# A change to a kernel

A Trainium2 kernel in Tile for eight cores. Each change is traced through the code before it is run; then its result is given, and at the end why.

## The inputs

From the reference program:

~~~python
D_MODEL = 1024
BATCH = 1
SEQ = 512
DEPTH = 1
D_PLE = 256
N_ATTN_HEADS = 8
HEAD_DIM = 64
D_ATTN = N_ATTN_HEADS * HEAD_DIM
N_GMLP_GROUPS = 8
GMLP_GROUP_DIM = 64
D_GMLP = N_GMLP_GROUPS * GMLP_GROUP_DIM
D_MIX = D_ATTN + D_GMLP
D_IN_PROJ = 3 * D_ATTN + 2 * D_GMLP
D_FF = 4 * D_MODEL
MOBA_BLOCK = 256
MOBA_TOPK = 3
Q_CHUNK = 128
GMLP_CHUNK = 128
ROPE_THETA = 500000.0
ROPE_DIM = HEAD_DIM // 4
NORM_EPS = 1e-6
NEG_INF = -1e30
kernel_name = "hymba_moba_gmlp_hybrid_layer"
_drawn_inputs = setup_float32
def setup_float32(seed: int = 0) -> dict:
    key = jax.random.key(0)
    ks = jax.random.split(key, 20)
    f32 = jnp.float32
    def nrm(k, shape, scale):
        return jax.random.normal(k, shape, f32) * scale
    def gain(k, shape):
        return 1.0 + 0.05 * jax.random.normal(k, shape, f32)
    return {
        "x": jax.random.normal(ks[0], (BATCH, SEQ, D_MODEL), f32),
        "p": jax.random.normal(ks[1], (DEPTH, BATCH, SEQ, D_PLE), f32),
        "mix_pre_g": gain(ks[2], (DEPTH, D_MODEL)),
        "w_in": nrm(ks[3], (DEPTH, D_MODEL, D_IN_PROJ), D_MODEL ** -0.5),
        "gmlp_ln_g": gain(ks[4], (DEPTH, D_GMLP)),
        "gmlp_ln_b": nrm(ks[5], (DEPTH, D_GMLP), 0.02),
        "w_s": nrm(ks[6], (DEPTH, N_GMLP_GROUPS, GMLP_CHUNK, GMLP_CHUNK), GMLP_CHUNK ** -0.5),
        "b_s": 1.0 + 0.1 * jax.random.normal(ks[7], (DEPTH, N_GMLP_GROUPS, GMLP_CHUNK), f32),
        "attn_out_g": gain(ks[8], (DEPTH, D_ATTN)),
        "gmlp_out_g": gain(ks[9], (DEPTH, D_GMLP)),
        "w_o": nrm(ks[10], (DEPTH, D_MIX, D_MODEL), D_MIX ** -0.5),
        "mix_post_g": gain(ks[11], (DEPTH, D_MODEL)),
        "mlp_pre_g": gain(ks[12], (DEPTH, D_MODEL)),
        "w_up": nrm(ks[13], (DEPTH, D_MODEL, D_FF), D_MODEL ** -0.5),
        "w_down": nrm(ks[14], (DEPTH, D_FF, D_MODEL), D_FF ** -0.5),
        "mlp_post_g": gain(ks[15], (DEPTH, D_MODEL)),
        "w_ple": nrm(ks[16], (DEPTH, D_PLE, D_MODEL), D_PLE ** -0.5),
        "w_ple_gate": nrm(ks[17], (DEPTH, D_MODEL, D_MODEL), D_MODEL ** -0.5),
        "b_ple_gate": nrm(ks[18], (DEPTH, D_MODEL), 0.02),
        "ple_post_g": gain(ks[19], (DEPTH, D_MODEL)),
    }
def setup_float32(seed=0):
    import zlib
    import numpy as np
    out = dict(_drawn_inputs(seed))
    spreads = {}
    factors = {}
    for name, (base, spread) in spreads.items():
        noise = np.random.default_rng([zlib.crc32(name.encode()), seed]).standard_normal(out[name].shape)
        drawn = base * np.exp(spread * noise) if base else spread * noise
        out[name] = __import__('jax').numpy.asarray(drawn.astype(out[name].dtype))
    for name, factor in factors.items():
        out[name] = (out[name] * factor).astype(out[name].dtype)
    return out
def setup_inputs():
    return {k: jnp.asarray(v).astype(jnp.bfloat16) for k, v in setup_float32(0).items()}
~~~

## The kernel

This version passes the check below.

~~~python
import numpy as np
import ml_dtypes
from concourse import mybir
import concourse.bass as bass
F32 = mybir.dt.float32
BF = mybir.dt.bfloat16
AF = mybir.ActivationFunctionType
ALU = mybir.AluOpType
AX = mybir.AxisListType
W8 = ("core_a", "core_b", "hbm")
G8 = [list(range(8))]
EPS = 1e-6
NEG = -1e30
def input_shard_spec():
    return {
        "gmlp_ln_g": (None, W8),
        "gmlp_ln_b": (None, W8),
        "w_s": (None, W8, None, None),
        "b_s": (None, W8, None),
        "w_up": (None, None, W8),
        "w_down": (None, W8, None),
    }
def _tables():
    pos = np.arange(512, dtype=np.float32)
    half = 8
    inv = np.float32(500000.0) ** (-np.arange(half, dtype=np.float32) / np.float32(half))
    ang = pos[:, None] * inv[None, :].astype(np.float32)
    cos, sin = np.cos(ang), np.sin(ang)
    c16 = np.concatenate([cos, cos], 1).reshape(4, 128, 16).transpose(1, 0, 2)
    s16 = np.concatenate([-sin, sin], 1).reshape(4, 128, 16).transpose(1, 0, 2)
    i = np.arange(128)
    quad = (i[:, None] % 32 == i[None, :] % 32).astype(np.float32)
    f32 = np.concatenate([c16.reshape(128, 64), s16.reshape(128, 64), quad], 1).astype(np.float32)
    ident = np.eye(128, dtype=np.float32)
    cmask = np.where(i[None, :] <= i[:, None], 0.0, NEG).astype(np.float32)
    tril_t = (i[:, None] <= i[None, :]).astype(np.float32)
    sel = np.zeros((128, 2, 32), np.float32)
    for r in range(8):
        for k in range(16):
            for m in range(2):
                sel[r * 16 + k, m, m * 16 + k] = 1
    ind = np.zeros((128, 2), np.float32)
    ind[:64, 0] = 1
    ind[64:, 1] = 1
    ones = np.zeros((128, 64), np.float32)
    ones[0] = 1
    qind = np.zeros((128, 128), np.float32)
    for q in range(4):
        qind[q, q * 32:(q + 1) * 32] = 1
    b16 = np.concatenate([cmask, tril_t, sel.reshape(128, 64), ones, ind, qind], 1).astype(ml_dtypes.bfloat16)
    return f32, b16, ident.astype(ml_dtypes.bfloat16)
def kernel(tc, ins, outs):
    nc = tc.nc
    out = outs[0]
    V, S, P, T, SP = nc.vector, nc.scalar, nc.gpsimd, nc.tensor, nc.sync
    f32np, b16np, idnp = _tables()
    f32d = nc.inline_tensor(f32np, name="tab_f32")
    b16d = nc.inline_tensor(b16np, name="tab_b16")
    idd = nc.inline_tensor(idnp, name="tab_id")
    E = mybir.EngineType
    with tc.sbuf_pool(name="sb", bufs=1) as sb, tc.psum_pool(name="ps", bufs=1) as psp:
        def st(shape, dt, name, bufs=1):
            return sb.tile(shape, dt, name=name, bufs=bufs)
        def pa(shape=(128, 512), dt=F32):
            return psp.tile(list(shape), dt, name="pa", tag="pa", bufs=4)
        def pt(shape, dt=BF):
            return psp.tile(list(shape), dt, name="pt", tag="pt", bufs=2)
        def pm(shape, dt=F32):
            return psp.tile(list(shape), dt, name="pm", tag="pm", bufs=1)
        def po(shape, dt=F32):
            return psp.tile(list(shape), dt, name="po", tag="po", bufs=1)
        xs = [st([128, 1024], BF, f"x{c}") for c in range(4)]
        win = st([128, 8, 5, 64], BF, "win")
        ident_t = st([128, 128], BF, "ident")
        cb = st([128, 514], BF, "cb")
        cf = st([128, 256], F32, "cf")
        gx = st([128, 8], BF, "gx")
        gst = st([24, 128], BF, "gst")
        ws = st([128, 128], BF, "ws")
        lng = st([128, 64], BF, "lng")
        lnb = st([128, 64], BF, "lnb")
        bsr = st([1, 128], BF, "bsr")
        G4 = st([4, 4, 256], BF, "G4")
        xr = st([64, 1024], BF, "xr")
        psb = st([64, 256], BF, "psb")
        wo = st([128, 8, 1024], BF, "wo")
        wup = st([128, 8, 512], BF, "wup")
        wdn = st([128, 4, 1024], BF, "wdn")
        wple = st([128, 2, 1024], BF, "wple")
        wgt = st([128, 8, 1024], BF, "wgt")
        def load_x(eng, c):
            eng.dma_start(out=xs[c][:], in_=ins["x"][0, c * 128:(c + 1) * 128, :])
        S.dma_start(out=ident_t[:], in_=idd[:])
        load_x(SP, 0)
        S.dma_start(out=gx[:], in_=ins["mix_pre_g"][0].rearrange("(p k) -> p k", k=8))
        load_x(S, 1)
        S.preload_act_table(AF.Gelu)
        pid_s = SP.partition_id()
        w5 = ins["w_in"][0].rearrange("(p kt) (b h d) -> p (kt b) h d", p=128, b=5, h=8)
        for a, b in ((0, 3), (3, 5), (5, 7), (7, 8)):
            SP.dma_start(out=win[:, a:b].rearrange("p k b d -> p (k b) d"),
                         in_=w5[:, a * 5:b * 5, bass.ds(pid_s, 1), :].rearrange("p b o d -> p b (o d)"))
        SP.dma_start(out=cf[:], in_=f32d[:])
        load_x(SP, 2)
        SP.dma_start(out=cb[:], in_=b16d[:])
        SP.dma_start(out=ws[:], in_=ins["w_s"][0, 0])
        load_x(SP, 3)
        P.dma_start(out=lnb[:], in_=ins["gmlp_ln_b"][0:1, :].broadcast_to([128, 64]))
        P.dma_start(out=bsr[:], in_=ins["b_s"][0, 0:1, :])
        P.dma_start(out=lng[:], in_=ins["gmlp_ln_g"][0:1, :].broadcast_to([128, 64]))
        def load_misc():
            P.dma_start(out=gst[8:16, 0:64], in_=ins["attn_out_g"][0].rearrange("(k p) -> k p", p=64))
            P.dma_start(out=gst[8:16, 64:128], in_=ins["gmlp_out_g"][0].rearrange("(k p) -> k p", p=64))
            P.dma_start(out=gst[16:24, :], in_=ins["mlp_post_g"][0].rearrange("(k p) -> k p", p=128))
            P.dma_start(out=gst[0:8, :], in_=ins["mlp_pre_g"][0].rearrange("(k p) -> k p", p=128))
            for j, nm_ in enumerate(("mix_post_g", "mlp_post_g", "ple_post_g", "b_ple_gate")):
                P.dma_start(out=G4[:, j, :], in_=ins[nm_][0].rearrange("(q f) -> q f", q=4))
        wov = ins["w_o"][0].rearrange("(b r d) n -> b d r n", b=2, d=64)
        def load_wo(b, r):
            SP.dma_start(out=wo[b * 64:(b + 1) * 64, r:r + 2, :], in_=wov[b, :, r:r + 2, :])
        def load_wo2(r):
            V.memset(wo[:, r:r + 2, 0:1], 0.0)
            load_wo(0, r)
            load_wo(1, r)
        def load_xr():
            V.memset(xr[:, 0:1], 0.0)
            for i in range(2):
                SP.dma_start(out=xr[i * 32:(i + 1) * 32, :], in_=ins["x"][0, bass.ds(pid_s * 32 + i * 256, 32), :])
        wupv = ins["w_up"][0].rearrange("(k p) n -> p k n", p=128)
        wdnv = ins["w_down"][0].rearrange("(k p) n -> p k n", p=128)
        wgtv = ins["w_ple_gate"][0].rearrange("(k p) n -> p k n", p=128)
        def load_wup(k):
            V.memset(wup[:, k:k + 2, 0:1], 0.0)
            SP.dma_start(out=wup[:, k:k + 2, :], in_=wupv[:, k:k + 2, :])
        def load_wdn(f):
            V.memset(wdn[:, f, 0:1], 0.0)
            SP.dma_start(out=wdn[:, f, :], in_=wdnv[:, f, :])
        def load_psb():
            for i in range(2):
                SP.dma_start(out=psb[i * 32:(i + 1) * 32, :], in_=ins["p"][0, 0, bass.ds(pid_s * 32 + i * 256, 32), :])
        def load_ple():
            V.memset(wple[:, :, 0:1], 0.0)
            for k in range(2):
                SP.dma_start(out=wple[:, k, :], in_=ins["w_ple"][0, k * 128:(k + 1) * 128, :])
        def load_wgt(k):
            V.memset(wgt[:, k, 0:1], 0.0)
            SP.dma_start(out=wgt[:, k, :], in_=wgtv[:, k, :])
        wz = st([128, 512], BF, "wz")
        V.memset(wz[:], 0.5)
        ident = ident_t[:]
        cmask = cb[:, 0:128]
        trilt = cb[:, 128:256]
        sel = cb[:, 256:320].rearrange("p (m c) -> p m c", m=2)
        ones1 = cb[0:1, 320:384]
        ind = cb[:, 384:386]
        qind = cb[0:4, 386:514]
        C16 = cf[:, 0:64].rearrange("p (c o d) -> p c o d", c=4, o=1)
        S16 = cf[:, 64:128].rearrange("p (c o d) -> p c o d", c=4, o=1)
        quad = cf[:, 128:256]
        nhalf = st([128, 4], F32, "nhalf")
        V.memset(nhalf[:], -0.5)
        H = range(2)
        st_src = [st([128, 2, 6], F32, f"st_src{i}") for i in H]
        st_all = [st([128, 8, 2, 6], F32, f"st_all{i}") for i in H]
        mixT = [st([128, 256], BF, f"mixT{i}") for i in H]
        mixA = [st([128, 8, 32], BF, f"mixA{i}") for i in H]
        hTm = [st([128, 8, 32], BF, f"hTm{i}") for i in H]
        hTa = [st([128, 8, 8, 32], BF, f"hTa{i}") for i in H]
        part = [st([128, 1024], BF, f"part{m}") for m in range(4)]
        pall = [st([128, 1024], BF, f"pall{m}") for m in range(4)]
        ob = [st([128, 256], BF, f"ob{i}") for i in H]
        oall = [st([128, 8, 256], BF, f"oall{i}") for i in H]
        opieces = {0: ((0, 128),), 1: tuple((q * 32, q * 32 + 32) for q in range(4))}
        so = [t[:] for t in st_all + mixA + hTa + pall] + [oall[i][a:b] for i in H for a, b in opieces[i]]
        with tc.collective(replica_groups=G8, shared_outs=so, sems=len(so)) as cc, \
                tc.manual_schedule(engines={E.PE, E.DVE, E.Activation}):
            sem_it = iter(cc.sems)
            def bcast(dst, src, **kw):
                sm = next(sem_it)
                inc = cc.remote_dma_broadcast_einops(dst, src, remote_sem=sm, **kw)
                return sm, inc
            def warm(n, wp=None):
                if wp is None:
                    wp = pa()[:]
                for _ in range(n):
                    T.matmul(wp, lhsT=wz[:, 0:wp.shape[0]], rhs=wz[:, 0:wp.shape[1]], start=True, stop=True)
            def v2(name, w=1, dt=F32):
                return [st([128, w], dt, f"{name}{i}") for i in H]
            ssx = v2("ssx", 2)
            ms = v2("ms", 2)
            rx = v2("rx", 2)
            A = [st([128, 2, 320], BF, f"A{i}") for i in H]
            qkT = [st([64, 2, 256], BF, f"qkT{i}") for i in H]
            uT = [st([128, 256], BF, f"uT{i}") for i in H]
            xT = [st([128, 8, 128], BF, f"xT{c}") for c in range(4)]
            gT = st([128, 24], F32, "gT")
            pj = {}
            tpx = {}
            def x_sq(c, eng):
                jk = st([128, 1024], BF, "jk", bufs=2)
                acc = ssx[c // 2][:, c % 2:c % 2 + 1]
                if eng is S:
                    S.activation(jk[:], xs[c][:], AF.Square, accum_out=acc)
                else:
                    eng.scalar_tensor_tensor(jk[:], xs[c][:], 1.0, xs[c][:], ALU.mult, ALU.mult, accum_out=acc)
            def x_tr(c):
                tpx[c] = pt([128, 8, 128]) if c < 2 else pa([128, 8, 128], BF)
                for k in range(8):
                    T.transpose(tpx[c][:, k, :], xs[c][:].rearrange("s (p k) -> s k p", k=8)[:, k, :], ident)
            def x_cp(c, a=0, b=8):
                if c >= 2:
                    V.tensor_copy(xT[c][:, a:b, :], tpx[c][:, a:b, :])
                    return
                V.tensor_tensor(xT[c][:, a:b, :], tpx[c][:, a:b, :],
                                gx[:, a:b].rearrange("p (k o) -> p k o", o=1).broadcast_to([128, b - a, 128]), ALU.mult)
            gxf = st([128, 8], F32, "gxf")
            win2 = st([128, 8, 320], BF, "win2")
            def fold(k):
                V.tensor_scalar(win2[:, k, :], win[:, k].rearrange("p b d -> p (b d)"), gxf[:, k:k + 1], None, ALU.mult)
            def x_r(i):
                V.tensor_scalar(ms[i][:], ssx[i][:], 1.0 / 1024, EPS, ALU.mult, ALU.add)
                P.tensor_tensor(rx[i][:], ms[i][:], nhalf[:, 0:2], ALU.pow)
            def x_r1(c):
                i, j = c // 2, slice(c % 2, c % 2 + 1)
                V.tensor_scalar(ms[i][:, j], ssx[i][:, j], 1.0 / 1024, EPS, ALU.mult, ALU.add)
                P.tensor_tensor(rx[i][:, j], ms[i][:, j], nhalf[:, 0:1], ALU.pow)
            def proj(ks, cs):
                for k in ks:
                    for c in cs:
                        T.matmul(pj[c][:], lhsT=xT[c][:, k, :], rhs=win[:, k].rearrange("p b d -> p (b d)") if c < 2 else win2[:, k, :],
                                 start=(k == 0), stop=(k == 7))
            def evac(c):
                if c >= 2:
                    S.activation(A[c // 2][:, c % 2, 0:192], pj[c][:, 0:192], AF.Copy, scale=rx[c // 2][:, c % 2:c % 2 + 1])
                    return
                V.tensor_scalar(A[c // 2][:, c % 2, 0:192], pj[c][:, 0:192], rx[c // 2][:, c % 2:c % 2 + 1], None, ALU.mult)
            def gelu(c):
                S.activation(A[c // 2][:, c % 2, 192:320], pj[c][:, 192:320], AF.Gelu, scale=rx[c // 2][:, c % 2:c % 2 + 1])
            rp = {}
            def rope(i):
                qk = A[i][:, :, 0:128].rearrange("p c (b d) -> p c b d", b=2)
                t1 = st([128, 2, 2, 16], F32, "t1", bufs=2)
                t2 = st([128, 2, 2, 16], F32, "t2", bufs=2)
                cs = slice(2 * i, 2 * i + 2)
                V.tensor_tensor(t1[:], qk[:, :, :, 0:16], C16[:, cs].broadcast_to([128, 2, 2, 16]), ALU.mult)
                V.tensor_tensor(t2[:, :, :, 0:8], qk[:, :, :, 8:16], S16[:, cs, :, 0:8].broadcast_to([128, 2, 2, 8]), ALU.mult)
                V.tensor_tensor(t2[:, :, :, 8:16], qk[:, :, :, 0:8], S16[:, cs, :, 8:16].broadcast_to([128, 2, 2, 8]), ALU.mult)
                rp[i] = (qk, t1, t2)
            def rope_b(i):
                qk, t1, t2 = rp[i]
                V.tensor_tensor(qk[:, :, :, 0:16], t1[:], t2[:], ALU.add)
            def stats(i):
                for j in H:
                    V.bn_stats(st_src[i][:, j, :], A[i][:, j, 256:320])
                sm, inc = bcast(st_all[i][:].rearrange("p r c s -> p r (c s)"), st_src[i][:].rearrange("p c s -> p (c s)"),
                                repeat="R p f -> S p R f")
                cc.wait_inc(sm, inc, acquire=[st_all[i][:]])
            qkp = {}
            def qk_tr(i):
                qps = pt([64, 2, 2, 128])
                for j in H:
                    for b in H:
                        T.transpose(qps[:, b, j, :], A[i][:, j, b * 64:(b + 1) * 64], ident)
                qkp[i] = qps
            def qk_cp(i):
                qps = qkp[i]
                V.tensor_scalar(qkT[i][:, 0, :], qps[:, 0].rearrange("p j d -> p (j d)"), 0.125, None, ALU.mult)
                V.tensor_copy(qkT[i][:, 1, :], qps[:, 1].rearrange("p j d -> p (j d)"))
            for i in H:
                V.memset(uT[i][0:64, :], 1.0)
            utp = {}
            def u_tr(i):
                ups = pt([128, 2, 128])
                for j in H:
                    T.transpose(ups[64:128, j, :], A[i][:, j, 192:256], ident)
                utp[i] = ups
            def u_cp(i):
                S.copy(uT[i][64:128, :], utp[i][64:128].rearrange("p j d -> p (j d)"))
            sps = {}
            def scores(c):
                sp = sps[c] = pa()
                qT = qkT[c // 2][:, 0, (c % 2) * 128:(c % 2 + 1) * 128]
                lo = 0
                if c >= 2:
                    T.matmul(sp[:, 0:256], lhsT=qT, rhs=qkT[0][:, 1, :], start=True, stop=False)
                    lo = 256
                n = (c + 1) * 128
                T.matmul(sp[:, lo:n], lhsT=qT, rhs=qkT[c // 2][:, 1, 0:n - lo], start=(c < 2), stop=False)
                T.matmul(sp[:, c * 128:n], lhsT=ident, rhs=cmask, start=False, stop=True)
            prs = [st([128, 512], BF, f"pr{c}") for c in range(4)]
            pTs = [st([128, 4, 128], BF, f"pT{c}") for c in range(4)]
            nms = [st([128, 1], F32, f"nms{c}") for c in range(4)]
            rss = [st([128, 1], F32, f"rss{c}") for c in range(4)]
            ris = [st([128, 1], F32, f"ris{c}") for c in range(4)]
            def mx(c):
                V.tensor_reduce(nms[c][:], sps[c][:, 0:(c + 1) * 128], AX.X, ALU.max, negate=True)
            def ex(c):
                n = (c + 1) * 128
                S.activation(prs[c][:, 0:n], sps[c][:, 0:n], AF.Exp, bias=nms[c][:, 0:1], accum_out=rss[c][:])
            def psc(c, eng):
                n = (c + 1) * 128
                V.reciprocal(ris[c][:], rss[c][:])
                eng.tensor_scalar(prs[c][:, 0:n], prs[c][:, 0:n], ris[c][:, 0:1], None, ALU.mult)
            def ptr(c, cp):
                pps = pt([128, 4, 128])
                for k in range(c + 1):
                    T.transpose(pps[:, k, :], prs[c][:, k * 128:(k + 1) * 128], ident)
                cp(pTs[c][:, 0:c + 1, :], pps[:, 0:c + 1, :])
            psM = {}
            wsT = st([128, 128], BF, "wsT")
            def ws_prep():
                wsT_ps = pt([128, 128])
                T.transpose(wsT_ps[:], ws[:], ident)
                V.tensor_tensor(wsT[:], wsT_ps[:], trilt, ALU.mult)
            def g_bias(i):
                psM[i] = po([128, 256])
                w2 = wsT[:].rearrange("p (o t) -> p o t", o=1).broadcast_to([128, 2, 128])
                b2 = bsr[:].rearrange("p (o t) -> p o t", o=1).broadcast_to([1, 2, 128])
                T.matmul(psM[i][64:128, :], lhsT=lnb[:], rhs=w2, start=True, stop=False)
                T.matmul(psM[i][64:128, :], lhsT=ones1, rhs=b2, start=False, stop=False)
            def pv(c):
                j = c % 2
                for k in range(c + 1):
                    T.matmul(psM[c // 2][0:64, j * 128:(j + 1) * 128], lhsT=A[k // 2][:, k % 2, 128:192], rhs=pTs[c][:, k, :], start=(k == 0), stop=(k == c))
            mv = [st([128, 2, 2], F32, f"mv{i}") for i in H]
            lv, rl = v2("lv", 2), v2("rl", 2)
            vn = [st([128, 2, 64], BF, f"vn{i}") for i in H]
            vg = [st([128, 2, 64], BF, f"vg{i}") for i in H]
            def aggr(i):
                for j in H:
                    V.bn_aggr(mv[i][:, j, :], st_all[i][:, :, j, :])
                V.tensor_scalar(lv[i][:], mv[i][:, :, 1], EPS, None, ALU.add)
                P.tensor_tensor(rl[i][:], lv[i][:], nhalf[:, 0:2], ALU.pow)
            def ln_apply(i):
                for j in H:
                    V.tensor_scalar(vn[i][:, j, :], A[i][:, j, 256:320], mv[i][:, j, 0:1], rl[i][:, j:j + 1], ALU.subtract, ALU.mult)
                V.tensor_tensor(vg[i][:], vn[i][:], lng[:].rearrange("p (o d) -> p o d", o=1).broadcast_to([128, 2, 64]), ALU.mult)
            def g_mm(i):
                for j in H:
                    T.matmul(psM[i][64:128, j * 128:(j + 1) * 128], lhsT=vg[i][:, j, :], rhs=wsT[:], start=False, stop=(j == 1))
            def mix_out(i):
                V.tensor_tensor(mixT[i][:], psM[i][:], uT[i][:], ALU.mult)
                sm, inc = bcast(mixA[i][:], mixT[i][:].rearrange("p (s f) -> p s f", s=8), rearrange="R p S f -> S p R f")
                cc.wait_inc(sm, inc, acquire=[mixA[i][:]])
            grow = [st([128, 256], F32, f"grow{j}") for j in range(3)]
            xmy = v2("xmy", 256)
            def gains():
                gT_ps2 = pt([128, 24])
                T.transpose(gT_ps2[:], gst[:], ident[0:24, 0:24])
                S.copy(gT[:], gT_ps2[:])
            def rows(j, alloc=pa):
                if j < 3:
                    gp = alloc([128, 256], F32)
                    T.matmul(gp[:], lhsT=qind, rhs=G4[:, j, :], start=True, stop=True)
                    S.copy(grow[j][:], gp[:])
                else:
                    i = j - 3
                    xp = alloc([128, 256], F32)
                    for q in range(4):
                        T.matmul(xp[q * 32:(q + 1) * 32, :], lhsT=ident[0:64, i * 32:(i + 1) * 32], rhs=xr[:, q * 256:(q + 1) * 256],
                                 start=True, stop=True)
                    S.copy(xmy[i][:], xp[:])
            mixG = [st([128, 8, 32], BF, f"mixG{i}") for i in H]
            sq = [st([128, 8, 32], BF, f"sq{i}") for i in H]
            mrag, rag = v2("mrag", 2), v2("rag", 2)
            psA, psB = {}, {}
            o1, o, og, h1 = v2("o1_", 256), v2("o_", 256), v2("og_", 256), v2("h1_", 256)
            h1b = v2("h1b_", 256, BF)
            h1T = [st([128, 8, 32], BF, f"h1T{i}") for i in H]
            ss1, m1, r1 = v2("ss1_"), v2("m1_"), v2("r1_")
            ss2, t2_, e2 = v2("ss2_"), v2("tt2_"), v2("e2_")
            jq = st([128, 256], BF, "jq")
            jv = st([128, 256], BF, "jv")
            def quad_sum(ss):
                pp = pm([128, 1])
                T.matmul(pp[:], lhsT=quad, rhs=ss, start=True, stop=True)
                return pp
            htp = {}
            def wo_a(i):
                if i == 0:
                    V.tensor_tensor(sq[i][:], mixA[i][:], mixA[i][:], ALU.mult)
                else:
                    S.activation(sq[i][:], mixA[i][:], AF.Square)
                V.tensor_tensor(mixG[i][:], mixA[i][:], gT[:, 8:16].rearrange("p (r o) -> p r o", o=1).broadcast_to([128, 8, 32]), ALU.mult)
            def wo_stat(i):
                rps = pm([128, 2])
                for r in range(8):
                    for q in range(4):
                        T.matmul(rps[q * 32:(q + 1) * 32, :], lhsT=sq[i][:, r, :], rhs=ind, start=(r == 0), stop=(r == 7))
                V.tensor_scalar(mrag[i][:], rps[:], 1.0 / 512, EPS, ALU.mult, ALU.add)
                P.tensor_tensor(rag[i][:], mrag[i][:], nhalf[:, 0:2], ALU.pow)
            def wo_mm(i):
                psA[i], psB[i] = pa([128, 256]), pa([128, 256])
                for r in range(8):
                    for q in range(4):
                        for b, ps in ((0, psA[i]), (1, psB[i])):
                            T.matmul(ps[q * 32:(q + 1) * 32, :], lhsT=mixG[i][b * 64:(b + 1) * 64, r, :],
                                     rhs=wo[b * 64:(b + 1) * 64, r, q * 256:(q + 1) * 256], start=(r == 0), stop=(r == 7))
            def wo_b(i):
                S.activation(o1[i][:], psA[i][:], AF.Copy, scale=rag[i][:, 0:1])
                V.scalar_tensor_tensor(o[i][:], psB[i][:], rag[i][:, 1:2], o1[i][:], ALU.mult, ALU.add)
                V.scalar_tensor_tensor(jv[:], o[i][:], 1.0, o[i][:], ALU.mult, ALU.mult, accum_out=ss1[i][:])
                P.tensor_tensor(og[i][:], o[i][:], grow[0][:], ALU.mult)
            def wo_c(i):
                pp = quad_sum(ss1[i][:])
                V.tensor_scalar(m1[i][:], pp[:], 1.0 / 1024, EPS, ALU.mult, ALU.add)
                P.tensor_tensor(r1[i][:], m1[i][:], nhalf[:, 0:1], ALU.pow)
            def wo_d1(i):
                V.scalar_tensor_tensor(h1b[i][:], og[i][:], r1[i][:, 0:1], xmy[i][:], ALU.mult, ALU.add)
                hps = pt([128, 2, 4, 32])
                for j in range(2):
                    T.transpose(hps[:, j].rearrange("p q i -> p (q i)"), h1b[i][:, j * 128:(j + 1) * 128], ident)
                htp[i] = hps
            def wo_d2(i):
                hps = htp[i]
                V.tensor_tensor(hTm[i][:].rearrange("p (q j) i -> p q j i", j=2), hps[:].rearrange("p j q i -> p q j i"),
                                gT[:, 0:8].rearrange("p (q j o) -> p q j o", q=4, o=1).broadcast_to([128, 4, 2, 32]), ALU.mult)
                S.copy(h1T[i][:].rearrange("p (q j) i -> p q j i", j=2), hps[:].rearrange("p j q i -> p q j i"))
                sm, inc = bcast(hTa[i][:].rearrange("p r k i -> p r (k i)"), hTm[i][:].rearrange("p k i -> p (k i)"), repeat="R p f -> S p R f")
                cc.wait_inc(sm, inc, acquire=[hTa[i][:]])
            def h1_a(i):
                V.scalar_tensor_tensor(h1[i][:], og[i][:], r1[i][:, 0:1], xmy[i][:], ALU.mult, ALU.add)
                V.scalar_tensor_tensor(jv[:], h1[i][:], 1.0, h1[i][:], ALU.mult, ALU.mult, accum_out=ss2[i][:])
            def h1_b(i):
                pp = quad_sum(ss2[i][:])
                V.tensor_scalar(t2_[i][:], pp[:], 1.0 / 1024, EPS, ALU.mult, ALU.add)
                V.scalar_tensor_tensor(e2[i][:], t2_[i][:], EPS, t2_[i][:], ALU.mult, ALU.mult)
            ple = v2("ple_", 256)
            pTt = st([128, 2, 64], BF, "pTt")
            ffT = st([128, 4, 4, 8, 16], BF, "ffT")
            def ple_tr():
                ppt = pt([128, 2, 64])
                for k in range(2):
                    T.transpose(ppt[:, k, :], psb[:, k * 128:(k + 1) * 128], ident[0:64, 0:64])
                V.tensor_copy(pTt[:], ppt[:])
            def ple_proj(i):
                plp = pa([128, 256])
                for k in range(2):
                    for q in range(4):
                        T.matmul(plp[q * 32:(q + 1) * 32, :], lhsT=pTt[:, k, i * 32:(i + 1) * 32], rhs=wple[:, k, q * 256:(q + 1) * 256],
                                 start=(k == 0), stop=(k == 1))
                S.activation(ple[i][:], plp[:], AF.Copy, scale=0.5)
            upp = {}
            def up_mm(i, f):
                ups = pa([128, 256])
                for k in range(8):
                    T.matmul(ups[:], lhsT=wup[:, k, f * 128:(f + 1) * 128], rhs=hTa[i][:, :, k, :], start=(k == 0), stop=(k == 7))
                upp[(i, f)] = ups
            def up_ev(i, f):
                ups = upp[(i, f)]
                rl1 = st([128, 256], F32, "relu", bufs=2)
                S.activation(rl1[:], ups[:], AF.Relu)
                rv = rl1[:].rearrange("p (r m k) -> p m r k", r=8, m=2)
                V.tensor_tensor(ffT[:, f, i * 2:i * 2 + 2], rv, rv, ALU.mult)
            def up(i, f):
                up_mm(i, f)
                up_ev(i, f)
            def down(m, h):
                dn = pa()
                for f in range(4):
                    T.matmul(dn[:], lhsT=ffT[:, f, m].rearrange("p r k -> p (r k)"),
                             rhs=wdn[:, f, h * 512:(h + 1) * 512], start=(f == 0), stop=(f == 3))
                (V.tensor_copy if h == 0 else S.copy)(part[m][:, h * 512:(h + 1) * 512], dn[:])
            def send(m):
                sm, inc = bcast(pall[m][:], part[m][:], rearrange="R (S i) f -> S (R i) f")
                cc.wait_inc(sm, inc, acquire=[pall[m][:]])
            yps, zps, yTp, zcp = {}, {}, {}, {}
            yg, h2, th, t4, tg = v2("yg_", 256), v2("h2_", 256), v2("th_", 256), v2("t4_", 256), v2("tg_", 256)
            zh, zc = v2("zh_", 256), v2("zc_", 256)
            yT = [st([128, 8, 32], BF, f"yT{i}") for i in H]
            ss3, m3, s3, ss4, m4, r4 = v2("ss3_"), v2("m3_"), v2("s3_"), v2("ss4_"), v2("m4_"), v2("r4_")
            def gate_mm(zp, lT, first, ks=range(8)):
                for k in ks:
                    for q in range(4):
                        T.matmul(zp[q * 32:(q + 1) * 32, :], lhsT=lT[:, k, :], rhs=wgt[:, k, q * 256:(q + 1) * 256],
                                 start=(first and k == 0), stop=(k == 7))
            def z_h(i):
                zp = pa([128, 256])
                T.matmul(zp[:], lhsT=qind, rhs=G4[:, 3, :], start=True, stop=False)
                gate_mm(zp, h1T[i], False)
                S.copy(zh[i][:], zp[:])
            def y_tr(i, mm):
                if mm == 0:
                    yTp[i] = po([128, 8, 32])
                    yps[i] = pt([128, 256], F32)
                for k in range(8):
                    T.matmul(yTp[i][:, k, mm * 16:(mm + 1) * 16], lhsT=pall[i * 2 + mm][:, k * 128:(k + 1) * 128],
                             rhs=sel[:, mm, mm * 16:(mm + 1) * 16], start=True, stop=True)
            def y_row(i, mm):
                for q in range(4):
                    T.matmul(yps[i][q * 32:(q + 1) * 32, :], lhsT=sel[:, mm, :], rhs=pall[i * 2 + mm][:, q * 256:(q + 1) * 256],
                             start=(mm == 0), stop=(mm == 1))
            def y_ev(i):
                V.tensor_tensor(yT[i][:], yTp[i][:], gT[:, 16:24].rearrange("p (k o) -> p k o", o=1).broadcast_to([128, 8, 32]), ALU.mult)
            def y_gate(i, ks=range(8)):
                if 0 in ks:
                    zcp[i] = pa([128, 256])
                gate_mm(zcp[i], yT[i], True, ks)
            def y_sq(i):
                S.activation(jq[:], yps[i][:], AF.Square, accum_out=ss3[i][:])
            def y_norm(i):
                pp = quad_sum(ss3[i][:])
                V.tensor_scalar(m3[i][:], pp[:], 1.0 / 1024, e2[i][:, 0:1], ALU.mult, ALU.add)
                P.tensor_tensor(s3[i][:], m3[i][:], nhalf[:, 0:1], ALU.pow)
                V.tensor_tensor(yg[i][:], yps[i][:], grow[1][:], ALU.mult)
                V.scalar_tensor_tensor(h2[i][:], yg[i][:], s3[i][:, 0:1], h1[i][:], ALU.mult, ALU.add)
            def p_sig(i):
                V.scalar_tensor_tensor(zc[i][:], zcp[i][:], s3[i][:, 0:1], zh[i][:], ALU.mult, ALU.add)
                S.activation(th[i][:], zc[i][:], AF.Tanh, scale=0.5)
                V.scalar_tensor_tensor(t4[i][:], th[i][:], 1.0, ple[i][:], ALU.add, ALU.mult)
                V.scalar_tensor_tensor(jv[:], t4[i][:], 1.0, t4[i][:], ALU.mult, ALU.mult, accum_out=ss4[i][:])
                V.tensor_tensor(tg[i][:], t4[i][:], grow[2][:], ALU.mult)
            def p_fin(i):
                pp = quad_sum(ss4[i][:])
                V.tensor_scalar(m4[i][:], pp[:], 1.0 / 1024, EPS, ALU.mult, ALU.add)
                P.tensor_tensor(r4[i][:], m4[i][:], nhalf[:, 0:1], ALU.pow)
                V.scalar_tensor_tensor(ob[i][:], tg[i][:], r4[i][:, 0:1], h2[i][:], ALU.mult, ALU.add)
                ov = out[0].rearrange("(i R r) (q f) -> i q r R f", R=8, i=2, q=4)
                sent = []
                for a, b in opieces[i]:
                    sent.append(bcast(oall[i][a:b], ob[i][a:b], repeat="R p f -> S p R f"))
                for (a, b), (sm, inc) in zip(opieces[i], sent):
                    cc.wait_inc(sm, inc, acquire=[oall[i][a:b]])
                    for q in range(a // 32, b // 32):
                        (SP if q % 2 == 0 or i == 0 else S).dma_start(out=ov[i, q], in_=oall[i][q * 32:(q + 1) * 32])
            pj[0], pj[1] = pa([128, 320]), pa([128, 320])
            wq = pm([128, 512])
            warm(5, wq[:])
            x_sq(0, S)
            x_tr(0)
            x_sq(1, S)
            x_cp(0, 0, 4)
            x_cp(0, 4, 8)
            x_r(0)
            load_misc()
            x_tr(1)
            proj(range(2), [0])
            x_cp(1, 0, 4)
            x_cp(1, 4, 8)
            V.tensor_copy(gxf[:], gx[:])
            for k in range(6):
                fold(k)
            proj(range(2), [1])
            for ks in ((2,), (3, 4), (5, 6), (7,)):
                proj(ks, [0])
                proj(ks, [1])
            warm(2, wq[:])
            evac(0)
            gelu(0)
            evac(1)
            load_wo2(0)
            gelu(1)
            x_sq(2, S)
            S.preload_act_table(AF.Exp)
            x_tr(2)
            warm(1, wq[:])
            rope(0)
            rope_b(0)
            stats(0)
            load_wo2(2)
            ws_prep()
            qk_tr(0)
            u_tr(0)
            warm(3, wq[:])
            u_cp(0)
            gains()
            fold(6)
            fold(7)
            qk_cp(0)
            scores(0)
            scores(1)
            x_cp(2, 0, 4)
            mx(0)
            ex(0)
            mx(1)
            load_wo2(4)
            ex(1)
            pj[2], pj[3] = pa([128, 320]), pa([128, 320])
            x_tr(3)
            proj(range(2), [2])
            rows(0, pm)
            warm(1)
            x_sq(3, S)
            psc(0, V)
            load_wo2(6)
            load_xr()
            aggr(0)
            psc(1, V)
            ptr(0, V.tensor_copy)
            x_cp(2, 4, 8)
            warm(1)
            ptr(1, V.tensor_copy)
            S.preload_act_table(AF.Gelu)
            g_bias(0)
            proj(range(2, 6), [2])
            x_r1(2)
            ln_apply(0)
            pv(0)
            pv(1)
            g_mm(0)
            mix_out(0)
            load_wup(0)
            x_r1(3)
            x_cp(3, 0, 4)
            x_cp(3, 4, 8)
            proj(range(6, 8), [2])
            proj(range(8), [3])
            evac(2)
            gelu(2)
            wo_a(0)
            load_wup(2)
            load_wup(4)
            load_wup(6)
            evac(3)
            gelu(3)
            S.preload_act_table(AF.Exp)
            wo_stat(0)
            wo_mm(0)
            rope(1)
            rope_b(1)
            stats(1)
            warm(1)
            qk_tr(1)
            u_tr(1)
            qk_cp(1)
            warm(1)
            scores(2)
            scores(3)
            wo_b(0)
            load_wdn(0)
            u_cp(1)
            mx(2)
            ex(2)
            wo_c(0)
            warm(2)
            rows(3, pt)
            mx(3)
            ex(3)
            wo_d1(0)
            psc(2, V)
            wo_d2(0)
            load_wdn(1)
            ptr(2, S.copy)
            warm(2)
            psc(3, V)
            aggr(1)
            load_wdn(2)
            ptr(3, V.tensor_copy)
            g_bias(1)
            warm(2)
            pv(2)
            pv(3)
            ln_apply(1)
            g_mm(1)
            mix_out(1)
            load_wdn(3)
            load_wgt(0)
            up_mm(0, 0)
            up_ev(0, 0)
            load_wgt(1)
            load_wgt(2)
            load_wgt(3)
            up_mm(0, 1)
            wo_a(1)
            wo_stat(1)
            wo_mm(1)
            up_ev(0, 1)
            up_mm(0, 2)
            wo_b(1)
            load_wgt(4)
            load_wgt(5)
            rows(4)
            up_mm(0, 3)
            up_ev(0, 2)
            load_wgt(6)
            wo_c(1)
            up_ev(0, 3)
            down(0, 0)
            wo_d1(1)
            wo_d2(1)
            load_wgt(7)
            down(0, 1)
            send(0)
            load_psb()
            load_ple()
            h1_a(0)
            down(1, 0)
            down(1, 1)
            send(1)
            h1_b(0)
            h1_a(1)
            rows(1)
            rows(2)
            up(1, 0)
            h1_b(1)
            up(1, 1)
            ple_tr()
            ple_proj(0)
            ple_proj(1)
            up(1, 2)
            up(1, 3)
            y_tr(0, 0)
            y_row(0, 0)
            y_tr(0, 1)
            y_row(0, 1)
            y_sq(0)
            y_ev(0)
            down(2, 0)
            y_norm(0)
            down(2, 1)
            send(2)
            down(3, 0)
            down(3, 1)
            send(3)
            z_h(0)
            y_gate(0)
            p_sig(0)
            y_tr(1, 0)
            y_row(1, 0)
            y_tr(1, 1)
            y_row(1, 1)
            y_ev(1)
            y_sq(1)
            z_h(1)
            p_fin(0)
            y_norm(1)
            y_gate(1)
            warm(6)
            p_sig(1)
            p_fin(1)
~~~

## The check

Each version is built for the chip and then run in the instruction-level simulator with its race detector on. The run must end, and the outputs must be finite and agree with the reference within bounds. A version can fail by a data race, a semaphore race, a deadlock, NaN or inf, wrong values, a read of memory that it has not written, or a refusal by the build. The simulator fills memory that was never written with NaN and refuses most reads of bytes that still belong to an earlier tile. Tile gives a tile its slot at its first write; tiles of one tag take their slots in the order in which the code first writes them, while other ready work may be reordered; a deadlock over slots is found when the kernel is built.

## Change 1, to the kernel above

~~~diff
--- before.py
+++ after.py
@@ -113,15 +113,17 @@
             P.dma_start(out=gst[8:16, 64:128], in_=ins["gmlp_out_g"][0].rearrange("(k p) -> k p", p=64))
             P.dma_start(out=gst[16:24, :], in_=ins["mlp_post_g"][0].rearrange("(k p) -> k p", p=128))
             P.dma_start(out=gst[0:8, :], in_=ins["mlp_pre_g"][0].rearrange("(k p) -> k p", p=128))
-            for j, nm_ in enumerate(("mix_post_g", "mlp_post_g", "ple_post_g", "b_ple_gate")):
-                P.dma_start(out=G4[:, j, :], in_=ins[nm_][0].rearrange("(q f) -> q f", q=4))
+            P.dma_start(out=G4[:, 0, :], in_=ins["mix_post_g"][0].rearrange("(q f) -> q f", q=4))
+        def load_g4():
+            V.memset(G4[:, 1:4, 0:1], 0.0)
+            for j, nm_ in ((1, "mlp_post_g"), (2, "ple_post_g"), (3, "b_ple_gate")):
+                SP.dma_start(out=G4[:, j, :], in_=ins[nm_][0].rearrange("(q f) -> q f", q=4))
         wov = ins["w_o"][0].rearrange("(b r d) n -> b d r n", b=2, d=64)
         def load_wo(b, r):
             SP.dma_start(out=wo[b * 64:(b + 1) * 64, r:r + 2, :], in_=wov[b, :, r:r + 2, :])
-        def load_wo2(r):
-            V.memset(wo[:, r:r + 2, 0:1], 0.0)
-            load_wo(0, r)
-            load_wo(1, r)
+        def load_wo1(b, r):
+            V.memset(wo[b * 64:(b + 1) * 64, r:r + 2, 0:1], 0.0)
+            load_wo(b, r)
         def load_xr():
             V.memset(xr[:, 0:1], 0.0)
             for i in range(2):
@@ -216,7 +218,7 @@
             gxf = st([128, 8], F32, "gxf")
             win2 = st([128, 8, 320], BF, "win2")
             def fold(k):
-                V.tensor_scalar(win2[:, k, :], win[:, k].rearrange("p b d -> p (b d)"), gxf[:, k:k + 1], None, ALU.mult)
+                (V if k < 6 else P).tensor_scalar(win2[:, k, :], win[:, k].rearrange("p b d -> p (b d)"), gxf[:, k:k + 1], None, ALU.mult)
             def x_r(i):
                 V.tensor_scalar(ms[i][:], ssx[i][:], 1.0 / 1024, EPS, ALU.mult, ALU.add)
                 P.tensor_tensor(rx[i][:], ms[i][:], nhalf[:, 0:2], ALU.pow)
@@ -498,16 +500,21 @@
                 gate_mm(zcp[i], yT[i], True, ks)
             def y_sq(i):
                 S.activation(jq[:], yps[i][:], AF.Square, accum_out=ss3[i][:])
-            def y_norm(i):
+            def y_norm1(i):
                 pp = quad_sum(ss3[i][:])
                 V.tensor_scalar(m3[i][:], pp[:], 1.0 / 1024, e2[i][:, 0:1], ALU.mult, ALU.add)
                 P.tensor_tensor(s3[i][:], m3[i][:], nhalf[:, 0:1], ALU.pow)
+            def y_norm2(i):
                 V.tensor_tensor(yg[i][:], yps[i][:], grow[1][:], ALU.mult)
                 V.scalar_tensor_tensor(h2[i][:], yg[i][:], s3[i][:, 0:1], h1[i][:], ALU.mult, ALU.add)
-            def p_sig(i):
+            def y_norm(i):
+                y_norm1(i)
+                y_norm2(i)
+            def p_sig1(i):
                 V.scalar_tensor_tensor(zc[i][:], zcp[i][:], s3[i][:, 0:1], zh[i][:], ALU.mult, ALU.add)
                 S.activation(th[i][:], zc[i][:], AF.Tanh, scale=0.5)
                 V.scalar_tensor_tensor(t4[i][:], th[i][:], 1.0, ple[i][:], ALU.add, ALU.mult)
+            def p_sig2(i):
                 V.scalar_tensor_tensor(jv[:], t4[i][:], 1.0, t4[i][:], ALU.mult, ALU.mult, accum_out=ss4[i][:])
                 V.tensor_tensor(tg[i][:], t4[i][:], grow[2][:], ALU.mult)
             def p_fin(i):
@@ -538,7 +545,7 @@
             x_cp(1, 0, 4)
             x_cp(1, 4, 8)
             V.tensor_copy(gxf[:], gx[:])
-            for k in range(6):
+            for k in range(8):
                 fold(k)
             proj(range(2), [1])
             for ks in ((2,), (3, 4), (5, 6), (7,)):
@@ -546,144 +553,145 @@
                 proj(ks, [1])
             warm(2, wq[:])
             evac(0)
+            load_wo1(0, 0)
             gelu(0)
             evac(1)
-            load_wo2(0)
+            load_wo1(1, 0)
             gelu(1)
-            x_sq(2, S)
             S.preload_act_table(AF.Exp)
             x_tr(2)
-            warm(1, wq[:])
             rope(0)
             rope_b(0)
+            load_wo1(0, 2)
             stats(0)
-            load_wo2(2)
+            load_wo1(1, 2)
             ws_prep()
             qk_tr(0)
             u_tr(0)
-            warm(3, wq[:])
             u_cp(0)
-            gains()
-            fold(6)
-            fold(7)
             qk_cp(0)
+            load_wo1(0, 4)
+            warm(1, wq[:])
             scores(0)
             scores(1)
             x_cp(2, 0, 4)
             mx(0)
+            load_wo1(1, 4)
             ex(0)
             mx(1)
-            load_wo2(4)
+            load_wo1(0, 6)
             ex(1)
             pj[2], pj[3] = pa([128, 320]), pa([128, 320])
+            gains()
             x_tr(3)
             proj(range(2), [2])
             rows(0, pm)
-            warm(1)
+            x_sq(2, S)
             x_sq(3, S)
             psc(0, V)
-            load_wo2(6)
-            load_xr()
+            load_wo1(1, 6)
+            psc(1, V)
             aggr(0)
-            psc(1, V)
             ptr(0, V.tensor_copy)
             x_cp(2, 4, 8)
             warm(1)
             ptr(1, V.tensor_copy)
             S.preload_act_table(AF.Gelu)
             g_bias(0)
-            proj(range(2, 6), [2])
+            proj(range(2, 5), [2])
             x_r1(2)
             ln_apply(0)
             pv(0)
             pv(1)
+            x_r1(3)
+            x_cp(3, 0, 4)
             g_mm(0)
             mix_out(0)
+            load_xr()
             load_wup(0)
-            x_r1(3)
-            x_cp(3, 0, 4)
             x_cp(3, 4, 8)
-            proj(range(6, 8), [2])
-            proj(range(8), [3])
+            proj(range(5, 8), [2])
+            proj(range(4), [3])
             evac(2)
             gelu(2)
             wo_a(0)
             load_wup(2)
             load_wup(4)
             load_wup(6)
+            wo_stat(0)
+            wo_mm(0)
+            proj(range(4, 8), [3])
+            wo_b(0)
+            load_wdn(0)
             evac(3)
             gelu(3)
             S.preload_act_table(AF.Exp)
-            wo_stat(0)
-            wo_mm(0)
             rope(1)
+            wo_c(0)
             rope_b(1)
             stats(1)
             warm(1)
             qk_tr(1)
             u_tr(1)
+            rows(3)
+            wo_d1(0)
+            wo_d2(0)
+            load_wdn(1)
             qk_cp(1)
-            warm(1)
+            u_cp(1)
+            warm(2)
             scores(2)
             scores(3)
-            wo_b(0)
-            load_wdn(0)
-            u_cp(1)
             mx(2)
+            load_wdn(2)
             ex(2)
-            wo_c(0)
+            mx(3)
+            load_wdn(3)
+            load_wgt(0)
+            ex(3)
+            psc(2, V)
+            load_wgt(1)
             warm(2)
-            rows(3, pt)
-            mx(3)
-            ex(3)
-            wo_d1(0)
-            psc(2, V)
-            wo_d2(0)
-            load_wdn(1)
             ptr(2, S.copy)
-            warm(2)
+            aggr(1)
+            load_wgt(2)
+            up_mm(0, 0)
             psc(3, V)
-            aggr(1)
-            load_wdn(2)
+            up_ev(0, 0)
             ptr(3, V.tensor_copy)
             g_bias(1)
-            warm(2)
+            up_mm(0, 1)
             pv(2)
             pv(3)
             ln_apply(1)
             g_mm(1)
             mix_out(1)
-            load_wdn(3)
-            load_wgt(0)
-            up_mm(0, 0)
-            up_ev(0, 0)
-            load_wgt(1)
-            load_wgt(2)
             load_wgt(3)
-            up_mm(0, 1)
+            load_g4()
+            up_ev(0, 1)
+            load_wgt(4)
+            up_mm(0, 2)
             wo_a(1)
+            load_wgt(5)
             wo_stat(1)
             wo_mm(1)
-            up_ev(0, 1)
-            up_mm(0, 2)
+            up_ev(0, 2)
+            up_mm(0, 3)
             wo_b(1)
-            load_wgt(4)
-            load_wgt(5)
+            load_wgt(6)
+            load_wgt(7)
             rows(4)
-            up_mm(0, 3)
-            up_ev(0, 2)
-            load_wgt(6)
             wo_c(1)
             up_ev(0, 3)
             down(0, 0)
             wo_d1(1)
             wo_d2(1)
-            load_wgt(7)
             down(0, 1)
             send(0)
             load_psb()
             load_ple()
             h1_a(0)
+            z_h(0)
             down(1, 0)
             down(1, 1)
             send(1)
@@ -691,6 +699,7 @@
             h1_a(1)
             rows(1)
             rows(2)
+            z_h(1)
             up(1, 0)
             h1_b(1)
             up(1, 1)
@@ -712,19 +721,22 @@
             down(3, 0)
             down(3, 1)
             send(3)
-            z_h(0)
             y_gate(0)
-            p_sig(0)
+            p_sig1(0)
             y_tr(1, 0)
             y_row(1, 0)
+            warm(1)
             y_tr(1, 1)
             y_row(1, 1)
             y_ev(1)
             y_sq(1)
-            z_h(1)
+            p_sig2(0)
+            y_gate(1, range(2))
+            y_norm1(1)
             p_fin(0)
-            y_norm(1)
-            y_gate(1)
+            y_norm2(1)
+            y_gate(1, range(2, 8))
             warm(6)
-            p_sig(1)
+            p_sig1(1)
+            p_sig2(1)
             p_fin(1)
~~~

### Trace

1. The hunks, in order.
 - `load_misc` keeps only `G4[:, 0, :]` on GpSimd; the new `load_g4` clears `G4[:, 1:4, 0:1]` and loads rows 1 to 3 on SP.
 - `load_wo2` becomes `load_wo1(b, r)`, with a half-partition memset and one DMA.
 - `fold` sends k = 6, 7 to GpSimd (`win2`, `win`, `gxf`).
 - `y_norm` and `p_sig` are split into two parts each.
 - The fold loop runs k = 0..7 early.
 - The long schedule hunk moves `gains`, `x_sq(2, S)`, `load_xr`, `wo_stat(0)`, `wo_mm(0)`, `wo_b(0)`, `wo_c(0)`, `rows(3)`, `wo_d1(0)`, `wo_d2(0)`, `up_mm(0, *)` and the weight loads. `rows(3, pt)` becomes `rows(3)`, so tag `pa`. Some `warm` calls go.
 - The tail moves `z_h(0)` and `z_h(1)` forward, splits `y_gate(1)` and interleaves `p_sig2(0)`, `y_norm1(1)` and `p_fin(0)`.

2. G4: does any reader precede its loader? `rows(0, pm)` reads `G4[:, 0, :]`, written in `load_misc()`. `rows(1)`, `rows(2)` and `z_h(0)` read rows 1, 2 and 3, and all come after `load_g4()`, which sits behind `mix_out(1)`. The memset covers partitions 0..3, column 0 of each row, and the DMA then overwrites it. This closes.

3. wo: the calls are (0,0), (1,0), (0,2), (1,2), (0,4), (1,4), (0,6), (1,6). Both halves of all eight r indices are written, the last before `wo_mm(0)`. Memset partition starts are 0 and 64. Nothing is left unwritten.

4. fold on GpSimd: `P.tensor_scalar(win2[:, k, :], ..., gxf[:, k:k+1], None, ALU.mult)` has only SBUF operands, so the PSUM ban in the Trainium skill's PSUM page is not touched. `gxf` is written by `V.tensor_copy(gxf[:], gx[:])` just before the loop. The first reader of `win2[:, 6]` is `proj(range(5, 8), [2])`, a tracked dependency across engines. This closes.

5. Projection split for c = 2, 3. `proj(range(2), [2])` needs `xT[2]` k = 0, 1, written by `x_cp(2, 0, 4)`. Then k = 2..4 and 5..7 follow `x_cp(2, 4, 8)`. For c = 3, k = 0..3 and 4..7 follow `x_cp(3, 4, 8)`; `start` falls at k = 0 and `stop` at k = 7. Each k appears once.

6. Tag `pa`, four banks, around the split. While `pj[3]` is open, `wo_mm(0)` takes `psA[0]` and `psB[0]`. The `tpx[3]` bank is released by `x_cp(3, 4, 8)`, and `pj[2]` by `evac(2)` and `gelu(2)`, both placed before. The highest count is `pj[2]`, `pj[3]`, `psA`, `psB`, which is four. Does the interleaving spoil `pj[3]`'s accumulation? The zero region is one bank, and `pj[3]` has its own. At `rows(3)` in tag `pa`, `wo_b(0)` has freed `psA` and `psB`, so there is room.

7. Tag `pt`, two banks, early part. `ws_prep` takes one and its V multiply frees it; `qk_tr(0)` and `u_tr(0)` then hold both. `u_cp(0)` and `qk_cp(0)` come next, with no new `pt` tile before them. `gains()` now stands after both. `ptr(0, ...)` and `ptr(1, ...)` are each emptied by their own copies. No trouble here.

8. Tag `pt`, second half. The new order reads:
 `qk_tr(1)`, `u_tr(1)`, `rows(3)`, `wo_d1(0)`, `wo_d2(0)`, `load_wdn(1)`, `qk_cp(1)`, `u_cp(1)`.
 `qk_tr(1)` writes `qps = pt([64, 2, 2, 128])`: bank 1 of 2. `u_tr(1)` writes `ups = pt([128, 2, 128])`: bank 2 of 2. `ptr(1)`'s tile has already been emptied.
 `rows(3)` now uses `pa`, so it takes no `pt` bank. `wo_d1(0)` then does `hps = pt([128, 2, 4, 32])` and transposes into it: a third `pt` tile with `bufs=2`.
 Who frees a bank? `qkp[1]` is read only by `qk_cp(1)`, in two V instructions. `utp[1]` is read only by `u_cp(1)`, `S.copy(uT[i][64:128, :], ...)`.

9. Can either release come before `hps` is needed? The block is opened with `tc.manual_schedule(engines={E.PE, E.DVE, E.Activation})`, which names exactly the three engines concerned. Taken as written order on each:
 - PE: qk transposes, u transposes, `rows(3)` matmuls, `hps` transposes (need a `pt` bank).
 - V: `wo_d1(0)` writes `h1b`, `wo_d2(0)` multiplies `hps` into `hTm[0]` (needs the transposes), then `qk_cp(1)`.
 - S: `rows(3)` copy, `S.copy(h1T[0], hps)` (needs the transposes), then `u_cp(1)`.
 PE waits for `qk_cp(1)` or `u_cp(1)`. V cannot reach `qk_cp(1)` until it passes the read of `hps`, and S cannot reach `u_cp(1)` until it passes its own. The cycle closes through both possible releases.

10. Was this avoided before the change? The old order was `qk_tr(1)`, `u_tr(1)`, `qk_cp(1)`, then `u_cp(1)`, and only later `rows(3, pt)` and `wo_d1(0)`; both banks were freed before their third user. The change moved `wo_d1(0)` and `wo_d2(0)` in front of both copies. Moving `rows(3)` to `pa` saves one `pt` tile, but `hps` itself still has none.

11. Could a reorder escape it? `qk_cp(1)` depends only on `qkp[1]`, so a scheduler free to hoist V work could run it ahead of the `hps` read. The body of `manual_schedule` is not printed; its name and engine list point to fixed order on PE, DVE and Activation. That is the one uncertainty.

12. Remaining places. `up_mm(0, 1)`, `up_mm(0, 2)` and `wo_mm(1)` use four `pa` banks: `up_ev(0, 1)` stands before `up_mm(0, 2)`, and `up_ev(0, 2)` before `up_mm(0, 3)`, while `psA[1]` and `psB[1]` live until `wo_b(1)`. `z_h(0)` reads `h1T[0]` from `wo_d2(0)` and `wgt` 0..7, all loaded earlier; `z_h(1)` follows `wo_d2(1)`.
 `y_gate(1, range(2))` opens `zcp[1]`, and `range(2, 8)` continues it with `start` false; `quad_sum` between them uses `pm`, another bank. `y_norm1(1)` reads `e2[1]` from `h1_b(1)`. `p_sig2(0)` follows `p_sig1(0)` and precedes `p_fin(0)`. These close.

13. Weighing: data coverage, operands and accumulation groups hold. The fault is the third `pt` tile at `wo_d1(0)`, whose only releases sit behind its own readers on both V and S. With written order kept on the three listed engines it is met on every run, and a cycle over slots shows already at the build. The forecast is a deadlock, with the remaining doubt on whether the scheduler may hoist `qk_cp(1)`.

Verdict before the run: it deadlocks (chance of passing: 10 in 100).

### Result

The version deadlocked.

~~~text
concourse.bass_interp.DeadlockException: Deadlock detected!
Tile pt_663 (needed by I-664, InstMatmult from kernel.py::414) is waiting for a slot of tag 'pt' (without tag= or offset=, a tile's tag is its name) of pool 'ps' (bufs=2); all of that tag's slots are held by pt_648, pt_653.
If the tiles on a line above must be live at the same time, raise bufs= for their tag or give some of them another tag.
Core 0, ins I-665, InstMatmult from kernel.py::414 deadlocked waiting for instruction I-664, InstMatmult from kernel.py::414 to start in instruction I-665
Core 0, ins I-666, InstTensorTensor from kernel.py::418 deadlocked waiting for instruction I-665, InstMatmult from kernel.py::414 to complete in instruction I-666
Core 0, ins I-666, InstTensorTensor from kernel.py::418 deadlocked waiting for instruction I-664, InstMatmult from kernel.py::414 to complete in instruction I-666
Core 0, ins I-667, InstTensorCopy from kernel.py::420 deadlocked waiting for instruction I-665, InstMatmult from kernel.py::414 to complete in instruction I-667
Core 0, ins I-667, InstTensorCopy from kernel.py::420 deadlocked waiting for instruction I-664, InstMatmult from kernel.py::414 to complete in instruction I-667
Core 0, ins I-667, InstTensorCopy from kernel.py::420 deadlocked waiting for instruction I-666, InstTensorTensor from kernel.py::418 to complete in instruction I-667
Core 0, ins I-668, InstRemoteDMABroadcastHostgenTriggerAnt from kernel.py::182 deadlocked waiting for instruction I-666, InstTensorTensor from kernel.py::418 to complete in instruction I-668
Core 0, ins I-669, InstRemoteWaitInc from kernel.py::422 deadlocked waiting for instruction I-668, InstRemoteDMABroadcastHostgenTriggerAnt from kernel.py::182 to complete in instruction I-669
Core 0, ins I-670, InstMemset from kernel.py::138 deadlocked waiting for instruction I-666, InstTensorTensor from kernel.py::418 to start in instruction I-670
Core 0, ins I-671, InstDMACopy from kernels/tile_own_9f715f376
~~~

## Trying a fix

Steps 8 and 9 found this: pt_663, needed by I-664 at line 414, is `hps` of `wo_d1(0)`; holders pt_648 and pt_653 are the `qk_tr(1)` and `u_tr(1)` tiles. I-666 and I-667 are its blocked readers. Moving only `qk_cp(1)` ahead frees one bank and keeps `wo_d1(0)` early.

~~~diff
--- before.py
+++ after.py
@@ -635,8 +635,8 @@
             u_tr(1)
             rows(3)
+            qk_cp(1)
             wo_d1(0)
             wo_d2(0)
             load_wdn(1)
-            qk_cp(1)
             u_cp(1)
             warm(2)
~~~

`qk_cp(1)` needs only the `qk_tr(1)` transposes, so V empties that bank before `hps` asks for it; the count in `pt` stays at two. `u_cp(1)` and both readers of `hps` still precede `ptr(2, S.copy)`. Tag `pa` peaks at four around `wo_mm(0)` and `up_mm(0, 3)`, and `pm` tiles are read in PE order. The residual risk is a fault elsewhere in the long reordering that the deadlock hid. Chance of passing: 88 in 100.

The patched version passed the check.

The run confirms that releasing one `pt` slot before `hps` ends the deadlock and that no hidden fault shows in the check; the patched version was not run on a chip. The patch cures the fault. It gives up `wo_d1(0)` ahead of `qk_cp(1)` on V; `u_cp(1)` stays behind. The forecast's "peaks at four" is false: in written order three `pa` tiles are live at each place.

## Why change 1 failed

The rule comes from the message: when all slots of a tag are held, a new tile waits until one is released. Under the fixed order on PE, DVE and Activation, that release must not stand, on its own engine, behind an instruction that waits for the new tile, nor itself depend on such an instruction. Before the change, both copies preceded `rows(3, pt)` and `wo_d1(0)`, so a slot was free for each.

On a chip. The build stops while the instructions are being ordered, so no program exists and nothing reaches a chip.

The trace in hindsight. The forecast of the trace was right, and by the real cause; steps 8 and 9 decided it.

Step 6 is false: "The highest count is `pj[2]`, `pj[3]`, `psA`, `psB`". `evac(2)` and `gelu(2)` precede `wo_mm(0)`, as that step itself says, so three are live there: `pj[3]`, `psA[0]`, `psB[0]`. In written order `tpx[2]`, `tpx[3]` and `pj[2]` make three earlier as well, after `proj(range(2), [2])`: a tile takes its slot at its first write, so `pj[3]` joins only at `proj(range(4), [3])`, after `x_cp(3, 4, 8)` has emptied `tpx[3]`. In step 12, "use four `pa` banks" counts the tiles written; with `up_ev(0, 1)` before `up_mm(0, 2)` and `up_ev(0, 2)` before `up_mm(0, 3)`, at most three of them are live at once.

Step 11 rested on the unprinted body of `manual_schedule`; the first result settles that `qk_cp(1)` was not hoisted.

To carry over. When a block that writes a tile of a shared tag is moved earlier under a fixed engine order, count the tag's live tiles at that write. If they already fill its slots, check that some release of an older one stands, on its own engine, before the first instruction that waits for the new tile, and depends on no such instruction elsewhere.
